# Attention value product with both V parts stationary at once, halves kept separately and summed on Pool, and `w_o` rows regrouped to match

A Trainium2 kernel in raw Bass, reviewed for correctness before it was run.

## The reference

~~~python
import jax, jax.numpy as jnp
from jax import lax
import numpy as np
D_MODEL = 1024
BATCH = 1
SEQ = 1024
DEPTH = 1
HEAD_DIM = 64
N_HEADS = 8
N_KV_HEADS = 2
GQA_GROUP = N_HEADS // N_KV_HEADS
ATTN_WIDTH = N_HEADS * HEAD_DIM
KV_WIDTH = N_KV_HEADS * HEAD_DIM
POOL_WIDTH = D_MODEL // 2
POOL_WINDOWS = (2, 4, 8, 16)
N_POOL_GROUPS = len(POOL_WINDOWS)
POOL_GROUP_DIM = POOL_WIDTH // N_POOL_GROUPS
MAX_POOL_WINDOW = max(POOL_WINDOWS)
IN_WIDTH = ATTN_WIDTH + 2 * KV_WIDTH + POOL_WIDTH
MIX_WIDTH = ATTN_WIDTH + POOL_WIDTH
WINDOW = 128
BLOCK = 128
ROT_DIM = HEAD_DIM // 4
ROPE_THETA = 500000.0
D_FF = 4 * D_MODEL
N_MOD = 6
EPS = 1e-6
MAX_START = 1024
kernel_name = "hybrid_swa_sink_pool_adaln_block"
def rms_norm(x, g):
    xf = x.astype(jnp.float32)
    y = xf * lax.rsqrt(jnp.mean(xf * xf, axis=-1, keepdims=True) + EPS)
    return (y * g.astype(jnp.float32)).astype(x.dtype)
def apply_partial_rope(x, cos, sin):
    half = ROT_DIM // 2
    x1 = x[..., :half]
    x2 = x[..., half:ROT_DIM]
    cos = cos.astype(x.dtype)
    sin = sin.astype(x.dtype)
    return jnp.concatenate([x1 * cos - x2 * sin, x2 * cos + x1 * sin, x[..., ROT_DIM:]], axis=-1)
def band_mask(n_blocks):
    n = jnp.arange(n_blocks)[:, None, None]
    i = jnp.arange(BLOCK)[None, :, None]
    j = jnp.arange(2 * BLOCK)[None, None, :]
    qpos = n * BLOCK + i
    kpos = (n - 1) * BLOCK + j
    return (kpos <= qpos) & (qpos - kpos < WINDOW) & (kpos >= 0)
def sliding_window_sink_attention(q, k, v, sinks):
    B, S = q.shape[0], q.shape[1]
    nb = S // BLOCK
    qb = q.reshape(B, nb, BLOCK, N_KV_HEADS, GQA_GROUP, HEAD_DIM)
    kb = k.reshape(B, nb, BLOCK, N_KV_HEADS, HEAD_DIM)
    vb = v.reshape(B, nb, BLOCK, N_KV_HEADS, HEAD_DIM)
    pad = ((0, 0), (1, 0), (0, 0), (0, 0), (0, 0))
    k_band = jnp.concatenate([jnp.pad(kb[:, :-1], pad), kb], axis=2)
    v_band = jnp.concatenate([jnp.pad(vb[:, :-1], pad), vb], axis=2)
    scores = jnp.einsum('bnqhgd,bnkhd->bnhgqk', qb, k_band).astype(jnp.float32)
    scores = scores * (HEAD_DIM ** -0.5)
    mask = band_mask(nb)[None, :, None, None]
    scores = jnp.where(mask, scores, jnp.float32(-1e30))
    sink = jnp.broadcast_to(sinks.astype(jnp.float32).reshape(1, 1, N_KV_HEADS, GQA_GROUP, 1, 1),
                            scores.shape[:-1] + (1,))
    probs = jax.nn.softmax(jnp.concatenate([scores, sink], axis=-1), axis=-1)[..., :-1]
    out = jnp.einsum('bnhgqk,bnkhd->bnqhgd', probs.astype(v.dtype), v_band)
    return out.reshape(B, S, ATTN_WIDTH)
def multiscale_pool(u):
    S = u.shape[1]
    uf = u.astype(jnp.float32)
    cs = jnp.cumsum(uf, axis=1)
    cs_pad = jnp.pad(cs, ((0, 0), (MAX_POOL_WINDOW, 0), (0, 0), (0, 0)))
    t = jnp.arange(S)
    means = []
    for g, w in enumerate(POOL_WINDOWS):
        win_sum = cs[:, :, g] - cs_pad[:, MAX_POOL_WINDOW - w:MAX_POOL_WINDOW - w + S, g]
        count = jnp.minimum(t + 1, w).astype(jnp.float32)[None, :, None]
        means.append(win_sum / count)
    mean = jnp.stack(means, axis=2)
    return (mean - uf).astype(u.dtype)
def setup_inputs(seed: int = 0) -> dict:
    key = jax.random.key(seed)
    ks = jax.random.split(key, 20)
    f32 = jnp.float32
    nrm = lambda k, shape, s: jax.random.normal(k, shape, f32) * s
    x = nrm(ks[0], (BATCH, SEQ, D_MODEL), 1.0)
    c = nrm(ks[1], (BATCH, D_MODEL), 1.0)
    start = jax.random.randint(ks[2], (BATCH, 1), 0, MAX_START, dtype=jnp.int32)
    positions = (start + jnp.arange(SEQ, dtype=jnp.int32)[None, :]).astype(jnp.int32)
    return {
        "x": x,
        "c": c,
        "positions": positions,
        "w_ada": nrm(ks[3], (DEPTH, D_MODEL, N_MOD * D_MODEL), 0.5 * D_MODEL ** -0.5),
        "b_ada": nrm(ks[4], (DEPTH, N_MOD * D_MODEL), 0.01),
        "norm1_g": 1.0 + nrm(ks[5], (DEPTH, D_MODEL), 0.05),
        "w_in": nrm(ks[6], (DEPTH, D_MODEL, IN_WIDTH), D_MODEL ** -0.5),
        "q_norm_g": 1.0 + nrm(ks[7], (DEPTH, HEAD_DIM), 0.05),
        "k_norm_g": 1.0 + nrm(ks[8], (DEPTH, HEAD_DIM), 0.05),
        "attn_sinks": nrm(ks[9], (DEPTH, N_HEADS), 0.5),
        "pool_w": nrm(ks[10], (DEPTH, N_POOL_GROUPS, POOL_GROUP_DIM, POOL_GROUP_DIM), POOL_GROUP_DIM ** -0.5),
        "pool_scale": 1.0 + nrm(ks[11], (DEPTH, POOL_WIDTH), 0.1),
        "w_o": nrm(ks[12], (DEPTH, MIX_WIDTH, D_MODEL), MIX_WIDTH ** -0.5),
        "norm2_g": 1.0 + nrm(ks[13], (DEPTH, D_MODEL), 0.05),
        "w_mlp_in": nrm(ks[14], (DEPTH, D_MODEL, D_FF), D_MODEL ** -0.5),
        "w_mlp_out": nrm(ks[15], (DEPTH, D_FF, D_MODEL), D_FF ** -0.5),
    }
def reference(x, c, positions, w_ada, b_ada, norm1_g, w_in, q_norm_g, k_norm_g, attn_sinks,
              pool_w, pool_scale, w_o, norm2_g, w_mlp_in, w_mlp_out):
    B, S, D = x.shape
    inv_freq = ROPE_THETA ** (-jnp.arange(0, ROT_DIM, 2, dtype=jnp.float32) / ROT_DIM)
    ang = positions.astype(jnp.float32)[..., None] * inv_freq
    cos, sin = jnp.cos(ang), jnp.sin(ang)
    cos_q, sin_q = cos[:, :, None, None, :], sin[:, :, None, None, :]
    cos_k, sin_k = cos[:, :, None, :], sin[:, :, None, :]
    c_act = jax.nn.silu(c)
    h_res = x
    for l in range(DEPTH):
        mod = (c_act @ w_ada[l] + b_ada[l])[:, None, :]
        sh1, sc1, g1, sh2, sc2, g2 = jnp.split(mod, N_MOD, axis=-1)
        h = rms_norm(h_res, norm1_g[l]) * (1.0 + sc1) + sh1
        proj = h @ w_in[l]
        q = proj[..., :ATTN_WIDTH].reshape(B, S, N_KV_HEADS, GQA_GROUP, HEAD_DIM)
        k = proj[..., ATTN_WIDTH:ATTN_WIDTH + KV_WIDTH].reshape(B, S, N_KV_HEADS, HEAD_DIM)
        v = proj[..., ATTN_WIDTH + KV_WIDTH:ATTN_WIDTH + 2 * KV_WIDTH].reshape(B, S, N_KV_HEADS, HEAD_DIM)
        u = proj[..., ATTN_WIDTH + 2 * KV_WIDTH:].reshape(B, S, N_POOL_GROUPS, POOL_GROUP_DIM)
        q = apply_partial_rope(rms_norm(q, q_norm_g[l]), cos_q, sin_q)
        k = apply_partial_rope(rms_norm(k, k_norm_g[l]), cos_k, sin_k)
        attn_out = sliding_window_sink_attention(q, k, v, attn_sinks[l])
        pooled = multiscale_pool(u)
        pool_out = jnp.einsum('bsgc,gcd->bsgd', pooled, pool_w[l])
        pool_out = pool_out.reshape(B, S, POOL_WIDTH) * pool_scale[l]
        mixed = jnp.concatenate([attn_out, pool_out], axis=-1) @ w_o[l]
        h_res = h_res + g1 * mixed
        h2 = rms_norm(h_res, norm2_g[l]) * (1.0 + sc2) + sh2
        ff = jnp.square(jax.nn.relu(h2 @ w_mlp_in[l])) @ w_mlp_out[l]
        h_res = h_res + g2 * ff
    return h_res
_drawn_inputs = setup_inputs
def setup_inputs(seed=0):
    import zlib
    import numpy as np
    out = dict(_drawn_inputs(seed))
    spreads = {}
    factors = {'b_ada': 3.505,
     'norm1_g': 5.162,
     'q_norm_g': 8.0,
     'k_norm_g': 8.0,
     'attn_sinks': 200.0,
     'pool_scale': 2.726,
     'norm2_g': 7.256}
    for name, (base, spread) in spreads.items():
        noise = np.random.default_rng([zlib.crc32(name.encode()), seed]).standard_normal(out[name].shape)
        drawn = base * np.exp(spread * noise) if base else spread * noise
        out[name] = __import__('jax').numpy.asarray(drawn.astype(out[name].dtype))
    for name, factor in factors.items():
        out[name] = (out[name] * factor).astype(out[name].dtype)
    return out
~~~

## The kernel before

This version passed the check below.

Parts that the change does not touch are left out, as marked.

~~~python
from contextlib import ExitStack
import concourse.bass as bass
import numpy as np
from concourse import mybir
P = 128
F32 = mybir.dt.float32
F32R = mybir.dt.float32r
BF16 = mybir.dt.bfloat16
I32 = mybir.dt.int32
ALU = mybir.AluOpType
ACT = mybir.ActivationFunctionType
AX_X = mybir.AxisListType.X
HEAD_DIM = 64
POOL_WINDOWS = (2, 4, 8, 16)
ROT_DIM = HEAD_DIM // 4
HALF = ROT_DIM // 2
ROPE_THETA = 500000.0
EPS = 1e-6
MAX_WINDOW = max(POOL_WINDOWS)
MASKED = -1e30
FB = 256
RING = 4
# ... lines 23 to 26 left out
ROUND_MAGIC = 12582912.0
PI_LIMIT = 3.1415925
def bcast(ap, axis, n):
    a = ap.unsqueeze(axis)
    shape = list(a.shape)
    shape[axis] = n
    return a.to_broadcast(shape)
def build(nc, x, c, positions, w_ada, b_ada, norm1_g, w_in, q_norm_g, k_norm_g, attn_sinks,
          pool_w, pool_scale, w_o, norm2_g, w_mlp_in, w_mlp_out, out):
    S, D = x.shape[1], x.shape[2]
    IN = w_in.shape[2]
    FF = w_mlp_in.shape[2]
    NH = attn_sinks.shape[1]
    PW = pool_scale.shape[1]
    AW = NH * HEAD_DIM
    KVW = (IN - AW - PW) // 2
    NKV = KVW // HEAD_DIM
    G = NH // NKV
    NP = pool_w.shape[1]
    NT = S // P
    KD = D // P
    NBLK = FF // FB
    NK = KD // 2
    HS = S // 2
    BAND = P + MAX_WINDOW
    NHD = NH + 2 * NKV
    QKV = AW + 2 * KVW
    SCALE = HEAD_DIM ** -0.5
# ... lines 55 to 62 left out
    with ExitStack() as ctx:
        def sem(name):
            return ctx.enter_context(nc.semaphore(name))
        def sb(name, shape, dt=F32):
            return ctx.enter_context(nc.sbuf_tensor(name, shape, dt))
        KB = 1024
        def over(name, shape, at, dt=F32):
            with ExitStack() as hold:
                if at:
                    hold.enter_context(nc.sbuf_tensor(name + "_below", [P, at // 4], F32))
                return hold.enter_context(nc.sbuf_tensor(name, shape, dt))
# ... lines 74 to 96 left out
        AT_SLOTS, AT_RAW, AT_ACC, AT_R, AT_H, AT_TOP = 0, 32 * KB, 48 * KB, 52 * KB, 132 * KB, 196 * KB
# ... lines 98 to 100 left out
        with ExitStack() as mix_ctx:
            mix_ctx.enter_context(nc.sbuf_tensor("below_mix", [P, AT_R // 4], F32))
            def mb(name, shape, dt=F32):
                return mix_ctx.enter_context(nc.sbuf_tensor(name, shape, dt))
# ... lines 105 to 141 left out
        TF = over("t_sums", [P, 3, NK, HS], AT_SLOTS)
        TL = over("t_sums_lo", [P, 3, NK, HS], AT_SLOTS, F32R)
        TH = over("t_sums_hi", [P, 3, NK, HS], AT_R + 36 * KB, F32R)
# ... lines 145 to 160 left out
        act_scr = nc.dram_tensor("act_scratch", [7, NBLK, P, HS], F32, kind="Internal").ap()
        x2_scr = nc.dram_tensor("x2_scratch", [NT, P, D], F32, kind="Internal").ap()
        psum = ctx.enter_context(nc.psum_tensor("psum", [P, 8, 512], F32))
# ... lines 164 to 172 left out
        EARLY = len(stream)
        WIDE = RING + NT
# ... lines 175 to 181 left out
        EARLY_USE = EARLY // WIDE + 1
        MLP_USE = EARLY_USE + (len(stream) - 4 - EARLY) // RING
        WO_POOL, WO_DVE = (0, 5, 6), (1, 2, 3, 4, 7)
        JOB_LOADS = (4, 4, 4, 3, 4, 4, 1, 0)
# ... lines 186 to 219 left out
        x_squared, x_root, x_scaled = sem("x_squared"), sem("x_root"), sem("x_scaled")
        x_turned = sem("x_turned")
        h_half, h_hi, h_lo = [sem("h_half0"), sem("h_half1")], sem("h_hi"), sem("h_lo")
        u_done, u_kept = sem("u_done"), sem("u_kept")
        band_done, pooled_kept, pout_done, pout_kept = sem("band_done"), sem("pooled_kept"), sem("pout_done"), sem("pout_kept")
        carry_added, carry_kept = sem("carry_added"), sem("carry_kept")
        q_done, kv_done = sem("q_done"), sem("kv_done")
        q_squared, kv_squared, qk_sums, qk_root = sem("q_squared"), sem("kv_squared"), sem("qk_sums"), sem("qk_root")
        q_gained, k_normed, qk_roped = sem("q_gained"), sem("k_normed"), sem("qk_roped")
        qk_turned, qk_hi, qk_lo = sem("qk_turned"), sem("qk_hi"), sem("qk_lo")
        v_hi, v_lo = sem("v_hi"), sem("v_lo")
        scored, max_ready, exped, den_ready, normed = (sem("scored"), sem("max_ready"), sem("exped"),
                                                       sem("den_ready"), sem("normed"))
        p_turned, pT_hi, pT_lo, pv_done, attn_kept = (sem("p_turned"), sem("pT_hi_ready"), sem("pT_lo_ready"),
                                                      sem("pv_done"), sem("attn_kept"))
        mix_hi, mix_lo = sem("mix_hi"), sem("mix_lo")
        wo_used = sem("wo_used")
        x2_gated = sem("x2_gated")
        x2_ready, x2_squared, x2_root, x2_scaled = sem("x2_ready"), sem("x2_squared"), sem("x2_root"), sem("x2_scaled")
        x2_turned, h2_hi, h2_lo, h2_lo_last = sem("x2_turned"), sem("h2_hi"), sem("h2_lo"), sem("h2_lo_last")
        h2_half = [sem("h2_half0"), sem("h2_half1")]
        g2_in = sem("g2_in")
        act_relu, act_kept = sem("act_relu"), sem("act_kept")
        x2_kept = [sem("x2_kept0"), sem("x2_kept1"), sem("x2_kept2")]
        t_made, t4_made, t3_made, t_hi, t_lo = sem("t_made"), sem("t4_made"), sem("t3_made"), sem("t_hi"), sem("t_lo")
        head_hi, head_lo_pool, head_lo_dve = sem("head_hi"), sem("head_lo_pool"), sem("head_lo_dve")
        head_done, head_relu, head_kept, head_mixed = sem("head_done"), sem("head_relu"), sem("head_kept"), sem("head_mixed")
        w1_summed, w1_hi, w1_lo = sem("w1_summed"), sem("w1_hi"), sem("w1_lo")
        up_done, first_kept, c11_relu, c11_kept, up_mixed = (sem("up_done"), sem("first_kept"), sem("c11_relu"),
                                                             sem("c11_kept"), sem("up_mixed"))
        act_stored = [sem(f"act_stored{q}") for q in range(7)]
        raw2_in = [sem(f"raw2_in{j}") for j in range(RAWS2)]
        w2_summed, op2_hi, op2_lo_pool, op2_lo_dve = sem("w2_summed"), sem("op2_hi"), sem("op2_lo_pool"), sem("op2_lo_dve")
        step_done, tile_done = sem("step_done"), sem("tile_done")
        y_first, y_mixed = sem("y_first_kept"), sem("y_mixed")
        xq_in = [sem("xq_in0"), sem("xq_in1")]
        out_quad = [sem("out_quad0"), sem("out_quad1"), sem("out_quad2")]
        own = {e: sem(f"own_{e}") for e in ("act", "dve", "pool")}
        block = ctx.enter_context(nc.Block())
        def hT(t):
            return (hT1[:, 0, :, :], hT1[:, 1, :, :]) if t == 1 else (hTh, hTl)
        def rq(t):
            return rqs[:, NHD_ROOTS * (t % 3):NHD_ROOTS * (t % 3) + NHD_ROOTS]
        def xT_banks(t):
            return banks({0: 6, 1: 4, 2: 4}.get(t, 1))
        def attn_bank(i, kv):
            return bank(7) if kv == 0 and i < NT - 2 else bank(0)
        def p_blocks(i, kv, blk=None):
            if blk is None:
                blk = 0 if i == 0 else 1
            return (kv if i == 0 else 2 * (2 * i + kv) - 2) + blk + 1
        NHD_ROOTS = NH + NKV
        QUADS = ("A11", "A22", "A12", "S1", "S3", "S2", "S4")
        QUAD_OF = {"P1": "A11", "P2": "A12", "P3": "S4", "P4": "A22", "P5": "S1", "P6": "S2", "P7": "S3"}
        HEAD = 2
        HEAD_HI = ((0, "A11"), (0, "A12"), (0, "A21"), (0, "A22"), (1, "A11"), (1, "A21"), (1, "A12"), (1, "A22"))
        HEAD_SUMS = ((0, "C11"), (0, "C21"), (1, "C11"), (1, "C21"), "B12", (0, "C12"), (0, "C22"), (1, "C12"), (1, "C22"))
        HEAD_OUT = tuple((b, c_) for b in range(2) for c_ in ("C11", "C21", "C12", "C22"))
        HEAD_BANK = {(0, "C11"): 0, (0, "C21"): 6, (1, "C11"): 7, (1, "C21"): 4, (0, "C12"): 1, (0, "C22"): 2,
                     (1, "C12"): 3, (1, "C22"): 5}
        HEAD_QUAD = {"C11": "A11", "C21": "A12", "C12": "S1", "C22": "A22"}
        UP_NEXT = ("P1", "P5", "P6", "P2", "P7", "P4", "P3")
        MIX = ("U2", "U3", "C22", "C21", "C12", "S3", "S1", "S2", "S4")
        SQUARES = ("A22", "A12", "A21")
        W1_SUMS = ("S1", "S2", "S3", "S4")
        DOWN = ("P1", "P6", "P2", "P7", "P5", "P4", "P3")
        W2_LOADS = {"P1": ("B11",), "P6": ("B22", "B12", "B11"), "P2": ("B21",), "P7": (), "P5": ("B12", "B11"),
                    "P4": ("B11", "B21"), "P3": ("B22",)}
        STEPS = len(DOWN) * NBLK
        LAST = 4
        AHEAD = 9
        Y_STEPS = ([("U2", j) for j in range(4)] + [(n, j) for j in range(4) for n in ("Y11g", "Y11")]
# ... lines 292 to 294 left out
        Y_COUNT = {what: n + 1 for n, what in enumerate(Y_STEPS)}
# ... lines 296 to 340 left out
        POOL_STEPS = (0, 2, 4)
# ... lines 342 to 408 left out
        ANG = NT * HALF
        @block.sync
        def _(sp):
# ... lines 412 to 428 left out
            sp.dma_start(poolw[:, :, :], pool_w[0].rearrange("g c d -> c g d")).then_inc(params_in, 16)
            sp.dma_start(gqk[:, 0, :], q_norm_g.to_broadcast([P, HEAD_DIM])).then_inc(params_in, 16)
            sp.dma_start(gqk[:, 1, :], k_norm_g.to_broadcast([P, HEAD_DIM])).then_inc(params_in, 16)
            sp.dma_start(sink, attn_sinks.to_broadcast([P, NH])).then_inc(params_in, 16)
            for t in range(NT):
# ... lines 434 to 437 left out
            def keep_x2(i):
                sp.wait_ge(x2_ready, i + 1)
                sp.dma_start(x2_scr[i], slots[:, i, :]).then_inc(x2_kept[x2_part(i)], 16)
            for n in range(place[("wo", 0)], len(stream)):
                kind, k = stream[n]
# ... lines 443 to 485 left out
            def load_step(n):
# ... lines 487 to 495 left out
                for j, quad in enumerate(W2_LOADS[name]):
                    i, h = int(quad[1]) - 1, int(quad[2]) - 1
                    sp.dma_start(raw2[s][:, 1 + j, :], w2[f, i, :, HS * h:HS * h + HS]).then_inc(raw2_in[s], 16)
            def load_x2(part, first, h):
                for j in range(4):
                    sp.dma_start(xq[:, part, j, :], x2_scr[first + j, :, HS * h:HS * h + HS]).then_inc(xq_in[part], 16)
            def store_out(part, first, h, name):
                for j in range(4):
                    sp.wait_ge(y_mixed, Y_COUNT[name, j])
# ... lines 505 to 564 left out
        def _(act):
            act.wait_ge(c_in, 16)
            nc.scalar.activation(ctmp, cin, ACT.Exp, scale=-1.0).then_inc(exp_c, 1)
            act.dma_start(rows[0:48, :], b_ada[0].rearrange("(j p) -> j p", p=P)).then_inc(rows_in, 16)
            act.dma_start(rows[48:56, :], norm1_g[0].rearrange("(j p) -> j p", p=P)).then_inc(rows_in, 16)
            act.dma_start(rows[56:64, :], norm2_g[0].rearrange("(j p) -> j p", p=P)).then_inc(rows_in, 16)
            act.dma_start(posi[64:72, :], positions[0].rearrange("(j p) -> j p", p=P)).then_inc(rows_in, 16)
            def square_x(t):
# ... lines 573 to 599 left out
            def hi_wu(j):
                a = landed(act, ("wu", j))
                nc.scalar.copy(wih[:, 2 * j:2 * j + 2, QKV:IN], a.rearrange("p (k n) -> p k n", k=2)).then_inc(wu_hi, 1)
            def hi_wqkv(k):
                a = landed(act, ("wqkv", k))
                nc.scalar.copy(wih[:, k, 0:QKV], a[:, 0:QKV]).then_inc(wqkv_hi, 1)
            square_x(0)
            square_x(1)
# ... lines 608 to 617 left out
                hi_wqkv(k)
            make_h_half(1)
            hi_wqkv(5)
            hi_h(1, 0)
            hi_wqkv(6)
            hi_wqkv(7)
            hi_h(1, 1)
            def hi_pT(i, kv):
                act.wait_ge(p_turned, 2 * i + kv + 1)
                if i >= 1:
                    act.wait_ge(pv_done, 2 * i + kv - 1)
                for blk in range(1 if i == 0 else 2):
                    nc.scalar.copy(pTh[:, kv, blk, :, :].rearrange("p h q -> p (h q)"), bank(4 + blk)).then_inc(pT_hi, 1)
            def keep_attn(i, kv):
                act.wait_ge(pv_done, 2 * i + kv + 1)
                o = attn_bank(i, kv).rearrange("p (m e q) -> p m e q", e=2, q=P)
                dst = slots[:, i, :].rearrange("p (m q) -> p m q", q=P)
                for e in range(2):
                    ins = nc.scalar.copy(dst[64 * e:64 * e + 64, 2 * kv:2 * kv + 2, :], o[0:64, :, e, :])
                ins.then_inc(attn_kept, 1)
            def exps(i, kv):
                act.wait_ge(max_ready, 2 * i + kv + 1)
                w = P if i == 0 else 2 * P
                for h in range(G):
                    hh = kv * G + h
                    nc.scalar.activation(pr[:, kv, h, 0:w], pr[:, kv, h, 0:w], ACT.Exp,
                                         bias=negm[:, hh:hh + 1], scale=rq(i)[:, hh:hh + 1], accum_out=den[:, hh:hh + 1])
                nc.scalar.activation(es[:, kv * G:kv * G + G], earg[:, kv * G:kv * G + G], ACT.Exp).then_inc(exped, 1)
            def normalise(i, kv):
                act.wait_ge(den_ready, 2 * i + kv + 1)
                w = P if i == 0 else 2 * P
                for h in range(G):
                    ins = nc.scalar.activation(pr[:, kv, h, 0:w], pr[:, kv, h, 0:w], ACT.Copy,
                                               scale=rden[:, kv * G + h:kv * G + h + 1])
# ... lines 652 to 655 left out
                    act.wait_ge(scored, 2 * i)
                for e in range(2):
                    r = slice(64 * e, 64 * e + 64)
                    nc.scalar.copy(qT[r, :, :].rearrange("p (m e) q -> p m e q", e=2)[:, :, e, :],
                                   bank(1)[r, :].rearrange("p (m q) -> p m q", q=P))
                nc.scalar.copy(kT[:, :, 0, i % 2, :],
                               psum[:, 2, 0:NKV * P].rearrange("p (g n) -> p g n", g=NKV)).then_inc(qk_hi, 1)
            def keep_pout(i):
                act.wait_ge(pout_done, i + 1)
                nc.scalar.copy(slots[:, i, D - PW:D], bank(7)).then_inc(pout_kept, 1)
            def hi_wo(k):
                a = landed(act, ("wo", k))
                nc.scalar.copy(woh[:, k, :], a).then_inc(wo_hi, 1)
            def hi_mix(i, h):
                if h == 0:
                    act.wait_ge(attn_kept, 2 * i + 2)
                else:
                    act.wait_ge(pout_kept, i + 1)
                if i >= 1:
                    act.wait_ge(wo_used, 2 * (i - 1) + h + 1)
                nc.scalar.copy(mTh[:, 4 * h:4 * h + 4, :],
                               slots[:, i, 512 * h:512 * h + 512].rearrange("p (k n) -> p k n", n=P)).then_inc(mix_hi, 1)
            def keep_u(t):
                act.wait_ge(u_done, t + 1)
                if t >= 2:
                    act.wait_ge(band_done, t - 1)
                nc.scalar.copy(usb[:, t % 2, :], bank(0)).then_inc(u_kept, 1)
            def square_q(t):
                act.wait_ge(q_done, t + 1)
                if t >= 1:
                    act.wait_ge(qk_sums, t)
                nc.scalar.activation(squares[:, 0:AW], bank(6), ACT.Square).then_inc(q_squared, 1)
            def square_kv(t):
                act.wait_ge(kv_done, t + 1)
                if t >= 1:
                    act.wait_ge(qk_sums, t)
                nc.scalar.activation(squares[:, AW:AW + KVW], psum[:, 3, 0:KVW], ACT.Square).then_inc(kv_squared, 1)
            def hi_v(t):
                if t >= 4:
# ... lines 695 to 766 left out
            def scale_x2(i):
                act.wait_ge(x2_root, i + 1)
                nc.scalar.activation(hx[:, :], slots[:, i, :], ACT.Copy, scale=r2[:, i:i + 1]).then_inc(x2_scaled, 1)
            def hi_h2(i, h):
                act.wait_ge(h2_half[h], i + 1)
                nc.scalar.copy(h2T[:, i, 0, 4 * h:4 * h + 4, :], h2F[:, i, 1, 4 * h:4 * h + 4, :]).then_inc(h2_hi, 1)
            def make_h2_half(i):
                act.wait_ge(x2_turned, 2 * i + 2)
# ... lines 775 to 779 left out
            def hi_head(b, quad):
                if (b, quad) == (0, "A21"):
                    act.wait_ge(wo_used, 2 * NT)
                landed(act, ("w1", 2 * b + int(quad[2]) - 1))
                nc.scalar.copy(head_op(b, quad)[:, 0, :, :], w1_quad(b, quad)).then_inc(head_hi, 1)
            def hi_t(x):
                if x == 2:
                    act.wait_ge(t4_made, 1)
                else:
                    act.wait_ge(t_made, 2 * NK)
                nc.scalar.copy(TH[:, x, :, :], TF[:, x, :, :]).then_inc(t_hi, 1)
            def hi_t3():
                act.wait_ge(t3_made, 1)
                nc.scalar.copy(h2T[:, NK:NT, 0, 0:NK, :], h2F[:, NK:NT, 1, 0:NK, :]).then_inc(t_hi, 1)
            def keep_head(b, c_):
                n, quad = head_out(b, c_), HEAD_QUAD[c_]
# ... lines 796 to 842 left out
            def hi_w1(b, name):
# ... lines 844 to 858 left out
                else:
                    w1_landed(act, b, 0 if quad == "A11" else 1)
                nc.scalar.copy(w1op[:, w1_slot(b, name), 0, :, :], w1_quad(b, quad)).then_inc(w1_hi, 1)
            def keep_first(b):
                act.wait_ge(up_done, up_count(b, "P1"))
                if b == HEAD:
                    act.wait_ge(x2_kept[1], 48)
                else:
                    act.wait_ge(up_mixed, mix_count(b - 1, "U3"))
                nc.scalar.copy(upt[:, 0, :], bank(4 * (b % 2))).then_inc(first_kept, 1)
            def keep_c11(b):
                act.wait_ge(up_done, up_count(b, "P2"))
# ... lines 871 to 887 left out
            def hi_step(n):
# ... lines 889 to 896 left out
                if step_name(n) == "P7":
                    nc.scalar.copy(o[:, 0, 0, :], r[:, 0, :])
                    nc.scalar.copy(o[:, 0, 1, :], chain[:, n % NBLK, :]).then_inc(op2_hi, 1)
                else:
                    nc.scalar.copy(o[:, 0, :, :], r[:, 0:2, :]).then_inc(op2_hi, 1)
            for i in range(3, NT):
                if i + 1 < NT:
# ... lines 904 to 961 left out
            for n in range(5, STEPS):
                hi_step(n)
                if n == NBLK + 4:
                    for j in range(4):
                        act.wait_ge(tile_done, 4 * (NBLK - 1) + j + 1)
                        nc.scalar.copy(yR[:, j, :], bank(j)).then_inc(y_first, 1)
        @block.vector
        def _(dve):
# ... lines 970 to 1250 left out
            def make_x2(i):
                dve.wait_ge(wo_used, 2 * i + 2)
                v.tensor_tensor(slots[:, i, :], banks(1 if i % 2 else 6), g1b[:, :], ALU.mult).then_inc(x2_gated, 1)
                a = landed(dve, ("x", i))
                dve.wait_ge(x2_gated, i + 1)
                v.tensor_tensor(slots[:, i, :], slots[:, i, :], a, ALU.add).then_inc(x2_ready, 1)
            def add_g2(k):
                if k == 0:
# ... lines 1259 to 1517 left out
        def _(pool):
# ... lines 1519 to 1524 left out
            own_p.step(g.memset(mhalf, -0.5))
            pool.wait_ge(ident_made, 2)
            own_p.step(g.memset(mask[:, 0:2 * P], 0.0))
            own_p.wait()
# ... lines 1529 to 1542 left out
            def less_token(i, n):
                return g.tensor_tensor(band[:, i, 0:n], band[:, i, 0:n], ident[:, 0:n], ALU.subtract)
            def root(dst, src, n, done):
                own_p.step(g.tensor_scalar(dst, src, 1.0 / n, EPS, ALU.mult, ALU.add))
                own_p.wait()
                g.tensor_tensor(dst, dst, mhalf[:, 0:dst.shape[1]], ALU.pow).then_inc(done, 1)
            own_p.step(g.memset(band[:, :, P:BAND], 0.0))
            for i, w in enumerate(POOL_WINDOWS):
                own_p.step(g.memset(band[:, i, 0:P], 1.0 / w))
            own_p.wait()
            for i, w in enumerate(POOL_WINDOWS):
                if i == NP - 1:
                    pool.wait_ge(x_squared, 2)
                    root(rx[:, 0:2], ssx[:, 0:2], D, x_root)
                for s in range(w - 1):
# ... lines 1558 to 1564 left out
                band_of(i, band[:, i, P:BAND], P)
            own_p.step(g.tensor_copy(small[:, 200:201], small[:, 164:165]))
            pool.wait_ge(own["pool"], own_p.n)
            g.tensor_copy(small[:, 201:202], small[:, 164:165]).then_inc(consts_made, 1)
            def normalise_last(i, kv):
                pool.wait_ge(den_ready, 2 * i + kv + 1)
                r = slice(kv * G, kv * G + G)
                g.tensor_tensor(pr[:, kv, :, :], pr[:, kv, :, :], bcast(rden[:, r], 2, 2 * P), ALU.mult).then_inc(normed, 1)
            def root_x(t):
                pool.wait_ge(x_squared, t + 1)
                root(rx[:, t:t + 1], ssx[:, t:t + 1], D, x_root)
            def lo_wo(k):
                pool.wait_ge(wo_hi, k + 1)
                g.tensor_tensor(wol[:, k, :], piece_at(place[("wo", k)]), woh[:, k, :].bitcast(F32),
                                ALU.subtract).then_inc(wo_lo_pool, 1)
            for t in range(NT):
                if t == 1:
                    root_x(3)
                elif 3 <= t and t + 1 < NT:
                    root_x(t + 1)
                pool.wait_ge(qk_sums, t + 1)
                if t >= 1:
                    pool.wait_ge(k_normed, t)
                root(rq(t), ssq, HEAD_DIM, qk_root)
                if t == 0:
                    root_x(2)
                    pool.wait_ge(params_in, 16 * 5)
                if t == NT - 1:
                    lo_wo(0)
                pool.wait_ge(k_normed, t + 1)
                if t == 0:
                    pool.wait_ge(trig_ready, 4)
                part = qkn[:, :, 0:ROT_DIM].rearrange("p h (a f) -> p h a f", a=2)
                for j in range(2):
                    own_p.step(g.tensor_tensor(rot[:, j, :, :, :], part, bcast(trig[:, t, 2 * j:2 * j + 2, :], 1, NHD),
                                               ALU.mult))
                own_p.wait()
                own_p.step(g.tensor_tensor(part[:, :, 0, :], rot[:, 0, :, 0, :], rot[:, 0, :, 1, :], ALU.subtract))
                g.tensor_tensor(part[:, :, 1, :], rot[:, 1, :, 0, :], rot[:, 1, :, 1, :], ALU.add).then_inc(qk_roped, 1)
                if t == 0:
                    pool.wait_ge(band_done, 1)
                    for i, w in enumerate(POOL_WINDOWS):
                        own_p.step(g.memset(band[:, i, 0:w], 1.0 / w))
                        own_p.wait()
                        band_of(i, band[:, i, 0:w], 0)
                        if i + 1 < NP:
                            own_p.step(less_token(i, w))
                            own_p.wait()
                    less_token(NP - 1, POOL_WINDOWS[-1]).then_inc(consts_made, 1)
            def root_x2(i):
                pool.wait_ge(x2_squared, i + 1)
                root(r2[:, i:i + 1], ss2[:, i:i + 1], D, x2_root)
            def lo_h2(i, h):
                pool.wait_ge(h2_hi, 2 * i + h + 1)
                if i >= NK:
                    pool.wait_ge(t_made, 2 * (i - NK) + 2)
                g.tensor_tensor(h2T[:, i, 1, 4 * h:4 * h + 4, :], h2F[:, i, 1, 4 * h:4 * h + 4, :],
                                h2T[:, i, 0, 4 * h:4 * h + 4, :].bitcast(F32), ALU.subtract).then_inc(h2_lo, 1)
            normalise_last(NT - 2, 0)
            lo_wo(5)
            lo_wo(6)
            normalise_last(NT - 2, 1)
            root_x2(0)
            normalise_last(NT - 1, 0)
            lo_h2(0, 0)
# ... lines 1630 to 1635 left out
            def sum_w1(b):
                for j in range(2):
                    w1_landed(pool, b, j)
                if b == HEAD:
                    pool.wait_ge(wo_used, 2 * NT)
                    pool.wait_ge(x2_turned, 2 * NT)
                else:
                    pool.wait_ge(w1_lo, 7 * kept_count(b - 1))
                q = {name: w1_quad(b, name) for name in ("A11", "A12", "A21", "A22", "S1", "S2", "S3", "S4")}
                g.tensor_tensor(q["S1"], q["A21"], q["A22"], ALU.add).then_inc(w1_summed, 1)
                pool.wait_ge(w1_summed, 4 * (b - HEAD) + 1)
                g.tensor_tensor(q["S2"], q["S1"], q["A11"], ALU.subtract).then_inc(w1_summed, 1)
                g.tensor_tensor(q["S3"], q["A11"], q["A21"], ALU.subtract).then_inc(w1_summed, 1)
                pool.wait_ge(w1_summed, 4 * (b - HEAD) + 3)
                g.tensor_tensor(q["S4"], q["A12"], q["S2"], ALU.subtract).then_inc(w1_summed, 1)
            def lo_w1(b, name):
                pool.wait_ge(w1_hi, up_count(b, name))
                o, quad = w1op[:, w1_slot(b, name), :, :, :], w1_quad(b, QUAD_OF[name])
                g.tensor_tensor(o[:, 1, :, :], quad, o[:, 0, :, :].bitcast(F32), ALU.subtract).then_inc(w1_lo, 1)
            def lo_step(n):
                pool.wait_ge(op2_hi, n + 1)
                o, r = op2[n % OPS2], raw2[n % RAWS2]
                if step_name(n) == "P7":
# ... lines 1659 to 1663 left out
            def lo_head(quad):
                pool.wait_ge(head_hi, HEAD_HI.index((0, quad)) + 1)
                o = head_op(0, quad)
                g.tensor_tensor(o[:, 1, :, :], w1_quad(0, quad), o[:, 0, :, :].bitcast(F32),
# ... lines 1668 to 1687 left out
        def _(pe):
            mm = nc.tensor.matmul
            def tr(o, i, rows_=P):
                return nc.tensor.transpose(o, i, ident[0:rows_, 0:rows_])
            def three(o, wh, wl, ah, al, first, last, adds=False):
                mm(o, wh, ah, start=first, stop=False, skip_group_check=adds)
                mm(o, wh, al, start=False, stop=False, skip_group_check=adds)
# ... lines 1695 to 1705 left out
            def turn_sums(o, sums):
                for k in range(o.shape[1] // P):
                    ins = tr(o[:, k * P:(k + 1) * P], sums[:, k * P:(k + 1) * P])
                return ins
            def project(o, a, b, t, u=False):
                for k in range(KD):
                    if u and k % 4 == 0:
# ... lines 1713 to 1718 left out
                    ins = three(o, h[:, k, :], l[:, k, :], wih[:, k, a:b], wil[:, k, a:b], k == 0, k == KD - 1)
                return ins
            def turn_p(i, kv):
                pe.wait_ge(normed, 2 * i + kv + 1)
                if kv:
                    pe.wait_ge(pT_lo, p_blocks(i, 0))
                else:
                    pe.wait_ge(max_ready, 2 * i + 2)
                for blk in range(1 if i == 0 else 2):
                    for h in range(G):
                        ins = tr(psum[:, 4 + blk, h * P:(h + 1) * P], pr[:, kv, h, blk * P:(blk + 1) * P])
                ins.then_inc(p_turned, 1)
            def attend(i, kv):
                pe.wait_ge(v_lo, i + 1)
                blocks = 1 if i == 0 else 2
                o = attn_bank(i, kv)[0:HEAD_DIM, :]
                for blk in range(blocks):
                    pe.wait_ge(pT_hi, p_blocks(i, kv, blk))
                    s = (i if blk == i % 2 else i - 1) % 4
                    hi, lo = (a[:, kv, blk, :, :].rearrange("p h q -> p (h q)") for a in (pTh, pTl))
                    mm(o, vv[:, s, kv, 0, :], hi, start=blk == 0, stop=False)
                    mm(o, vv[:, s, kv, 1, :], hi, start=False, stop=False)
                    pe.wait_ge(pT_lo, p_blocks(i, kv, blk))
                    ins = mm(o, vv[:, s, kv, 0, :], lo, start=False, stop=blk == blocks - 1)
                ins.then_inc(pv_done, 1)
            def score(i, kv):
                if kv:
                    pe.wait_ge(max_ready, 2 * i + 1)
                elif i >= 1:
                    pe.wait_ge(pT_lo, p_blocks(i - 1, 1))
                else:
                    pe.wait_ge(h_half[1], 3)
                for h in range(G):
                    w = P if i == 0 else 2 * P
                    o = psum[:, 4 + h // 2, (h % 2) * 256:(h % 2) * 256 + w]
                    for a in range(2):
# ... lines 1755 to 1760 left out
            def project_u(t):
                if t >= 1:
                    pe.wait_ge(u_kept, t)
                if t >= 3:
                    pe.wait_ge(attn_kept, 2 * (t - 2))
                project(bank(0), QKV, IN, t, u=True).then_inc(u_done, 1)
            def pool_out(i):
# ... lines 1768 to 1774 left out
                if i >= 2:
                    pe.wait_ge(attn_kept, 2 * (i - 2) + 1)
                for j in range(NP):
                    ins = mm(psum[:, 7, j * P:(j + 1) * P], poolw[:, j, :], pooledT[:, j * P:(j + 1) * P],
# ... lines 1779 to 1805 left out
            pe.wait_ge(posf_ready, 1)
            tr(psum[:, 4, 0:72], rows[0:72, :], 72).then_inc(rows_turned, 1)
            pe.wait_ge(mod_summed, KD)
            for k in range(KD):
# ... lines 1810 to 1824 left out
            project_u(0)
            project(bank(6), 0, AW, 0).then_inc(q_done, 1)
            project(psum[:, 3, 0:2 * KVW], AW, QKV, 0).then_inc(kv_done, 1)
            project_u(1)
            pool_windows(0)
            turn_x(2)
            pe.wait_ge(q_gained, 1)
            project(bank(6), 0, AW, 1).then_inc(q_done, 1)
            pool_out(0)
            pe.wait_ge(v_lo, 1)
            project(psum[:, 3, 0:2 * KVW], AW, QKV, 1).then_inc(kv_done, 1)
            turn_qk(0)
            project_u(2)
# ... lines 1838 to 1840 left out
            for t in range(2, NT):
# ... lines 1842 to 1855 left out
                pe.wait_ge(q_gained, t)
                project(bank(6), 0, AW, t).then_inc(q_done, 1)
                if t == 2:
                    for h in range(2):
# ... lines 1860 to 1865 left out
                pe.wait_ge(v_lo, t)
                project(psum[:, 3, 0:2 * KVW], AW, QKV, t).then_inc(kv_done, 1)
                turn_p(t - 2, 1)
                pe.wait_ge(pout_kept, t)
# ... lines 1870 to 1898 left out
            def turn_x2(i, h):
# ... lines 1900 to 1903 left out
                elif h == 1:
                    pe.wait_ge(pT_lo, p_blocks(NT - 1, 1))
                    pe.wait_ge(h2_half[1], i)
                elif i >= 1:
# ... lines 1908 to 1920 left out
            def attend_late(i, kv):
                pe.wait_ge(attn_kept, 2 * i + kv)
                attend(i, kv)
            project_out(0, 0)
# ... lines 1925 to 1969 left out
            def up_product(b, name):
# ... lines 1971 to 1999 left out
                ins.then_inc(up_done, 1)
            def head_half(b, c_, quad, tokens, kk, first, last):
                head_lo_made(pe, b, quad)
                w, o = head_op(b, quad), bank(HEAD_BANK[b, c_]).rearrange("p (i s) -> p i s", s=P)
# ... lines 2004 to 2007 left out
            early, late = slice(0, NK), slice(NK, NT)
            pe.wait_ge(attn_kept, 2 * NT)
            pe.wait_ge(h2_lo, 2 * NK)
            for b in range(2):
                for c_ in ("C11", "C21"):
# ... lines 2013 to 2015 left out
                    head_half(b, c_, "A" + c_[1] + "1", early, 0, True, False)
                    head_half(b, c_, "A" + c_[1] + "2", early, NK, False, True).then_inc(head_done, 1)
                if b == 0:
                    turn_x2(NT - 1, 0)
# ... lines 2020 to 2033 left out
            for b in range(HEAD, NBLK):
                for name in UP_NEXT:
                    up_product(b, name)
                    n = b - HEAD - KD - 1
                    if n in (0, 1) and name == "P6":
                        at = 3 if b % 2 else 7
                        pe.wait_ge(job_summed, 32)
                        pe.wait_ge(up_mixed, mix_count(b - 1, "C21"))
                        mm(bank(at), ones[:, :], acc[:, HS * n:HS * n + HS], start=True, stop=True).then_inc(mod_turned, 1)
            def down_tile(n, j):
                name, p, f = step_name(n), n // NBLK, n % NBLK
# ... lines 2045 to 2055 left out
                    elif name == "P2":
                        pe.wait_ge(y_first, j + 1)
                    else:
                        pe.wait_ge(y_mixed, Y_COUNT[{"P7": "U2", "P5": "Y11g", "P4": "U3", "P3": "E"}[name], j])
                cut = slice(j * P, (j + 1) * P)
                three(bank(first + j), o[:, 0, 0, cut], o[:, 1, 0, cut], o[:, 0, 1, :], o[:, 1, 1, :],
                      fresh and f == 0, f == NBLK - 1, not fresh).then_inc(tile_done, 1)
            for n in range(STEPS - LAST):
                for j in range(4):
                    down_tile(n, j)
            for j in range(4):
                for n in range(STEPS - LAST, STEPS):
                    down_tile(n, j)
_INS = ["x", "c", "positions", "w_ada", "b_ada", "norm1_g", "w_in", "q_norm_g", "k_norm_g", "attn_sinks",
        "pool_w", "pool_scale", "w_o", "norm2_g", "w_mlp_in", "w_mlp_out"]
def kernel(**inputs):
    import concourse.bacc as bacc
    from concourse.bass_utils import run_bass_kernel_spmd
    nc = bacc.Bacc("TRN2", target_bir_lowering=False, num_devices=1)
    arrays, args = {}, []
    for name in _INS:
        a = np.ascontiguousarray(inputs[name])
        arrays[f"in_{name}"] = a
        args.append(nc.dram_tensor(f"in_{name}", a.shape, mybir.dt.from_np(a.dtype), kind="ExternalInput").ap())
    shape = inputs["x"].shape
    result = nc.dram_tensor("out_0", shape, F32, kind="ExternalOutput").ap()
    build(nc, *args, result)
    r = run_bass_kernel_spmd(nc, [arrays], core_ids=[0])
    return r.results[0]["out_0"]
~~~

## The change

For tiles 0 to NT-3 the attention output is computed with V's high and low parts side by side as one 128-column stationary operand. Each key block then takes two matmuls instead of three, and all 128 output partitions are used. ACT copies the upper 64 rows into the tile's own slot and the lower 64 rows into the next tile's still unused slot, and Pool adds the two under a new semaphore `attn_added`. The kept layout becomes one KV group per partition half, so the host permutes the attention rows of `w_o` to match.

~~~diff
--- before.py
+++ after.py
@@ -231,8 +231,9 @@
         scored, max_ready, exped, den_ready, normed = (sem("scored"), sem("max_ready"), sem("exped"),
                                                        sem("den_ready"), sem("normed"))
         p_turned, pT_hi, pT_lo, pv_done, attn_kept = (sem("p_turned"), sem("pT_hi_ready"), sem("pT_lo_ready"),
                                                       sem("pv_done"), sem("attn_kept"))
+        attn_added = sem("attn_added")
         mix_hi, mix_lo = sem("mix_hi"), sem("mix_lo")
         wo_used = sem("wo_used")
         x2_gated = sem("x2_gated")
         x2_ready, x2_squared, x2_root, x2_scaled = sem("x2_ready"), sem("x2_squared"), sem("x2_root"), sem("x2_scaled")
@@ -261,8 +262,10 @@
         def rq(t):
             return rqs[:, NHD_ROOTS * (t % 3):NHD_ROOTS * (t % 3) + NHD_ROOTS]
         def xT_banks(t):
             return banks({0: 6, 1: 4, 2: 4}.get(t, 1))
+        def in_halves(i):
+            return i < NT - 2
         def attn_bank(i, kv):
             return bank(7) if kv == 0 and i < NT - 2 else bank(0)
         def p_blocks(i, kv, blk=None):
             if blk is None:
@@ -629,12 +632,14 @@
                 for blk in range(1 if i == 0 else 2):
                     nc.scalar.copy(pTh[:, kv, blk, :, :].rearrange("p h q -> p (h q)"), bank(4 + blk)).then_inc(pT_hi, 1)
             def keep_attn(i, kv):
                 act.wait_ge(pv_done, 2 * i + kv + 1)
-                o = attn_bank(i, kv).rearrange("p (m e q) -> p m e q", e=2, q=P)
-                dst = slots[:, i, :].rearrange("p (m q) -> p m q", q=P)
-                for e in range(2):
-                    ins = nc.scalar.copy(dst[64 * e:64 * e + 64, 2 * kv:2 * kv + 2, :], o[0:64, :, e, :])
+                o, d = attn_bank(i, kv), slice(HEAD_DIM * kv, HEAD_DIM * kv + HEAD_DIM)
+                ins = nc.scalar.copy(slots[d, i, 0:AW], o[0:HEAD_DIM, :])
+                if in_halves(i):
+                    if i >= 1:
+                        act.wait_ge(attn_added, i)
+                    ins = nc.scalar.copy(slots[d, i + 1, 0:AW], o[HEAD_DIM:P, :])
                 ins.then_inc(attn_kept, 1)
             def exps(i, kv):
                 act.wait_ge(max_ready, 2 * i + kv + 1)
                 w = P if i == 0 else 2 * P
@@ -667,9 +672,12 @@
                 a = landed(act, ("wo", k))
                 nc.scalar.copy(woh[:, k, :], a).then_inc(wo_hi, 1)
             def hi_mix(i, h):
                 if h == 0:
-                    act.wait_ge(attn_kept, 2 * i + 2)
+                    if in_halves(i):
+                        act.wait_ge(attn_added, i + 1)
+                    else:
+                        act.wait_ge(attn_kept, 2 * i + 2)
                 else:
                     act.wait_ge(pout_kept, i + 1)
                 if i >= 1:
                     act.wait_ge(wo_used, 2 * (i - 1) + h + 1)
@@ -1576,8 +1584,11 @@
             def lo_wo(k):
                 pool.wait_ge(wo_hi, k + 1)
                 g.tensor_tensor(wol[:, k, :], piece_at(place[("wo", k)]), woh[:, k, :].bitcast(F32),
                                 ALU.subtract).then_inc(wo_lo_pool, 1)
+            def add_halves(i):
+                pool.wait_ge(attn_kept, 2 * i + 2)
+                g.tensor_tensor(slots[:, i, 0:AW], slots[:, i, 0:AW], slots[:, i + 1, 0:AW], ALU.add).then_inc(attn_added, 1)
             for t in range(NT):
                 if t == 1:
                     root_x(3)
                 elif 3 <= t and t + 1 < NT:
@@ -1610,8 +1621,10 @@
                         if i + 1 < NP:
                             own_p.step(less_token(i, w))
                             own_p.wait()
                     less_token(NP - 1, POOL_WINDOWS[-1]).then_inc(consts_made, 1)
+                if t >= 2:
+                    add_halves(t - 2)
             def root_x2(i):
                 pool.wait_ge(x2_squared, i + 1)
                 root(r2[:, i:i + 1], ss2[:, i:i + 1], D, x2_root)
             def lo_h2(i, h):
@@ -1730,13 +1743,19 @@
                 ins.then_inc(p_turned, 1)
             def attend(i, kv):
                 pe.wait_ge(v_lo, i + 1)
                 blocks = 1 if i == 0 else 2
-                o = attn_bank(i, kv)[0:HEAD_DIM, :]
+                o = attn_bank(i, kv) if in_halves(i) else attn_bank(i, kv)[0:HEAD_DIM, :]
                 for blk in range(blocks):
                     pe.wait_ge(pT_hi, p_blocks(i, kv, blk))
                     s = (i if blk == i % 2 else i - 1) % 4
                     hi, lo = (a[:, kv, blk, :, :].rearrange("p h q -> p (h q)") for a in (pTh, pTl))
+                    if in_halves(i):
+                        v2 = vv[:, s, kv, :, :].rearrange("p h d -> p (h d)")
+                        mm(o, v2, hi, start=blk == 0, stop=False)
+                        pe.wait_ge(pT_lo, p_blocks(i, kv, blk))
+                        ins = mm(o, v2, lo, start=False, stop=blk == blocks - 1)
+                        continue
                     mm(o, vv[:, s, kv, 0, :], hi, start=blk == 0, stop=False)
                     mm(o, vv[:, s, kv, 1, :], hi, start=False, stop=False)
                     pe.wait_ge(pT_lo, p_blocks(i, kv, blk))
                     ins = mm(o, vv[:, s, kv, 0, :], lo, start=False, stop=blk == blocks - 1)
@@ -2067,15 +2086,21 @@
                 for n in range(STEPS - LAST, STEPS):
                     down_tile(n, j)
 _INS = ["x", "c", "positions", "w_ada", "b_ada", "norm1_g", "w_in", "q_norm_g", "k_norm_g", "attn_sinks",
         "pool_w", "pool_scale", "w_o", "norm2_g", "w_mlp_in", "w_mlp_out"]
+def by_groups(w):
+    a = np.asarray(w)
+    depth, rows, cols = a.shape
+    attn = rows // 2
+    first = a[:, :attn].reshape(depth, 2, attn // (2 * HEAD_DIM), HEAD_DIM, cols).swapaxes(1, 2)
+    return np.concatenate([first.reshape(depth, attn, cols), a[:, attn:]], axis=1)
 def kernel(**inputs):
     import concourse.bacc as bacc
     from concourse.bass_utils import run_bass_kernel_spmd
     nc = bacc.Bacc("TRN2", target_bir_lowering=False, num_devices=1)
     arrays, args = {}, []
     for name in _INS:
-        a = np.ascontiguousarray(inputs[name])
+        a = np.ascontiguousarray(by_groups(inputs[name]) if name == "w_o" else inputs[name])
         arrays[f"in_{name}"] = a
         args.append(nc.dram_tensor(f"in_{name}", a.shape, mybir.dt.from_np(a.dtype), kind="ExternalInput").ap())
     shape = inputs["x"].shape
     result = nc.dram_tensor("out_0", shape, F32, kind="ExternalOutput").ap()
~~~

## The check

The check is the build for the chip, then a run in the instruction-level simulator with its race detector on. The run must end, and the outputs must be finite and agree with the reference within bounds. The ways it can end:

A. it passes
B. a data race: two accesses to the same memory (SBUF, PSUM or DRAM) that nothing orders, a PSUM bank conflict among them
C. a semaphore race: a wait that different increments can meet, or an increment or clear that is not ordered with a wait and can change what the wait sees
D. deadlock or hang: instructions wait on each other for ever, whether the build finds the cycle, the simulator stops, or the run times out
E. NaN or inf turns up in an output or on the way
F. wrong values: finite, but they differ from the reference by more than the check allows
G. a read of memory that was never written or still holds another tile's data, or an access out of bounds
H. the build refuses the kernel: no space, an operand or instruction that the hardware rules do not allow, or a check of the builder such as low-precision accumulation
I. the chip stops the program with an error

## The review, before the run

**Layout.** `keep_attn` puts head 4·kv+h, dimension d at partition 64·kv+d, column block h. Chunk h of `w_o` must therefore hold old row kv·256+h·64+d at new row h·128+kv·64+d. `by_groups` reshapes 512 rows to (2, 4, 64) and swaps to (4, 2, 64), which is exactly that. Tiles NT-2 and NT-1 use the same layout through the first copy. Safe.

**Matmul.** `v2` is [128 keys, 128], and `o` is one bank of 512 fp32 over 128 partitions. Rows 0–63 get v_hi·(p_hi+p_lo) and rows 64–127 get v_lo·(p_hi+p_lo). `start=blk == 0` and the closing `stop` are right for one block and for two. The sum adds only the small lo·lo term. Banks 0 and 7 were already guarded as whole banks, because U and the pool output fill them. Safe.

**Counts.** `attn_kept` still rises once per `(i, kv)`, so the old waits keep their meaning. `attn_added` rises six times, for tiles 0..5, from Pool alone. `hi_mix(i, 0)` waits for i+1, or for 2i+2 on `attn_kept` in the last two tiles. Safe.

**Scratch before tile i.** Slot i+1 columns 0:512 are written one tile earlier than before. The staged input weights are split into `wih` and `wil` for the projections that precede this attention. `keep_pout` writes only columns 512:1024. Both KV halves are written before `add_halves(i)` passes `attn_kept >= 2*i + 2`, so nothing uninitialised is read.

**Scratch after tile i-1 (least trusted).** `add_halves(i-1)` reads `slots[:, i, 0:AW]` as tile i-1's low half. The next writer of those bytes is the first copy of `keep_attn(i, 0)`: `ins = nc.scalar.copy(slots[d, i, 0:AW], o[0:HEAD_DIM, :])`. The guard `act.wait_ge(attn_added, i)` comes after that copy, in front of the write to slot i+1, which `add_halves(i-1)` never touches. The guard covers kv=1, since ACT has passed it by then, but not kv=0.

Other edges might order the pair:
- The copy waits `pv_done >= 2*i + 1`. Behind that stand P, V and the rope of tile i.
- Pool issues `qk_roped` for tiles i and i+1 before `add_halves(i-1)`, which ends Pool trip i+1. Those increments prove nothing about the add.
- For i = 1..4, Pool's next trip begins with `root_x(i+3)`. If its scaling or turn precedes the attention on ACT or PE, it orders the pair by accident. Those lines are not shown.
- For i = 5 there is no such root, because `t + 1 < NT` fails at t = 7. Pool's later trip-7 products ahead of `add_halves(5)` are the root and rope of tile 7 and `lo_wo(0)`. Nothing visible makes the attention of tile 5 wait for them.
- A chain through the reuse of a `wo` staging slot would need ACT to take a late `wo` piece before this keep, which seems unlikely.
- Tile 6 is safe without a guard. Its `normalise_last(NT - 2, 0)` runs on Pool after `add_halves(5)` and feeds `normed`, then `turn_p`, then `pv_done`.

With real numbers: at i = 5, Pool's read of partitions 0–63 of slot 5 in `add_halves(4)` and ACT's write of `slots[0:64, 5, 0:512]` have no shown edge between them. The add probably finishes a trip earlier in time, so values may well be right. An ordering-based race detector would still object.

**Deadlock.** Pool now blocks at the end of trip t until `keep_attn(t-2, 1)`. Its next work, `root_x(t+2)`, must not be needed on ACT before that keep. `project_u(t+1)` already waits for the same keep, so this looks fine, but ACT's hidden order leaves some doubt.

**Build rules.** ACT moves data between 64-partition halves as before. Pool reads and writes only SBUF. One semaphore is added. No objection.

Chances: A 24, B 61, C 1, D 8, E 0, F 3, G 1, H 2, I 0.
Forecast: B

## The result

The version failed with a data race.

~~~text
RaceCondition: Single-core race (core 0)
WRITE(slots) without proper synchronization with prior op READ(slots) which is Pool instruction #146, but this WRITE is only synchronized with Pool instructions through #145.
Prior Instruction I-5120 :  PL TensorTensor wait:S[attn_kept]>=10 out=[dt.float32@slots_set+4096:[[8192, 128], [1, 512]]] in=[dt.float32@slots_set+4096:[[8192, 128], [1, 512]], dt.float32@slots_set+5120:[[8192, 128], [1, 512]]] op=AluOpType.add  update:S[attn_added]++1
Current Instruction I-1557 : ACT TensorCopy wait:S[pv_done]>=11 out=[dt.float32@slots_set+5120:[[8192, 64], [1, 512]]] in=[dt.float32@psum_set+3584:[[4096, 64], [1, 512]]] 
~~~

## The repair

A later version passed the same check. Against the failing version:

~~~diff
--- before.py
+++ after.py
@@ -628,22 +628,22 @@
             def hi_pT(i, kv):
                 act.wait_ge(p_turned, 2 * i + kv + 1)
                 if i >= 1:
                     act.wait_ge(pv_done, 2 * i + kv - 1)
                 for blk in range(1 if i == 0 else 2):
                     nc.scalar.copy(pTh[:, kv, blk, :, :].rearrange("p h q -> p (h q)"), bank(4 + blk)).then_inc(pT_hi, 1)
             def keep_attn(i, kv):
                 act.wait_ge(pv_done, 2 * i + kv + 1)
                 o, d = attn_bank(i, kv), slice(HEAD_DIM * kv, HEAD_DIM * kv + HEAD_DIM)
+                if 1 <= i <= NT - 2:
+                    act.wait_ge(attn_added, i)
                 ins = nc.scalar.copy(slots[d, i, 0:AW], o[0:HEAD_DIM, :])
                 if in_halves(i):
-                    if i >= 1:
-                        act.wait_ge(attn_added, i)
                     ins = nc.scalar.copy(slots[d, i + 1, 0:AW], o[HEAD_DIM:P, :])
                 ins.then_inc(attn_kept, 1)
             def exps(i, kv):
                 act.wait_ge(max_ready, 2 * i + kv + 1)
                 w = P if i == 0 else 2 * P
                 for h in range(G):
                     hh = kv * G + h
                     nc.scalar.activation(pr[:, kv, h, 0:w], pr[:, kv, h, 0:w], ACT.Exp,
                                          bias=negm[:, hh:hh + 1], scale=rq(i)[:, hh:hh + 1], accum_out=den[:, hh:hh + 1])
~~~

## Why

**Which two instructions.** The message names a Pool `TensorTensor` that waits for `attn_kept` at 10. In `add_halves(i)` the wait is `2 * i + 2`, so i = 4. Its operands agree: with 1024 columns per slot, it reads offsets 4096 and 5120, which are slots 4 and 5. The read of slot 5 fetches tile 4's low half.

The other instruction is an ACT copy that waits for `pv_done` at 11. In `keep_attn(i, kv)` the wait is `2 * i + kv + 1`, which gives 11 for i = 5, kv = 0. It writes 64 partitions at offset 5120 and reads PSUM offset 3584 = 7·512, bank 7, which is what `attn_bank(5, 0)` returns. It is therefore the copy

`ins = nc.scalar.copy(slots[d, i, 0:AW], o[0:HEAD_DIM, :])`

**Why nothing orders them.** The change lends slot i+1 to tile i, so slot 5 first holds tile 4's low half and then tile 5's own result. ACT may write the result only after Pool has read the low half. `add_halves(4)` reports that read as the fifth increment of `attn_added`.

The wait for that value exists, `act.wait_ge(attn_added, i)` with i = 5. It stands after the copy into slot 5 and before the copy into slot 6, which `add_halves(4)` does not touch. The first copy at kv = 0 thus runs with no wait on the add. At kv = 1 ACT has already passed the wait.

**"Through #145".** `add_halves(4)` ends Pool trip t = 6. The Pool instruction issued just before it is the last rope addition, which increments `qk_roped`. ACT is ordered with Pool up to the instruction before the add, and that fits a chain through this increment. The message does not name the chain, and the lines that would carry it are left out.

**The repair.** It moves the wait ahead of the first copy and widens its condition to `if 1 <= i <= NT - 2:`. At i = 5, ACT now waits for five adds before writing slot 5, so the missing edge really exists. This is a cure, not a silenced check. The wait can be met: `add_halves(i-1)` needs `attn_kept` at 2·i, which ACT has already raised by then, and the later version ran to its end.

The bounds match the slots that are lent. Slots 1 to 6 serve as scratch for tiles 0 to 5. Slot 0 and slot 7 never do.

Removing the nested `if i >= 1` takes away nothing, because the moved wait still precedes the second copy. No other line of the failing version changed. The two-matmul product, `by_groups` and `hi_mix` had no part in the fault, and `add_halves`, whose read is the other side of the race, stayed as it was.

**Not settled.** The report names only tile 5. Whether tiles 1 to 4 were ordered by other edges is not shown. Tile 6 had no wait either, but Pool issues `normalise_last(NT - 2, 0)` after `add_halves(5)`, and that step feeds `normed`, `turn_p` and `pv_done`. Its new wait is probably redundant. A repair with `i < NT - 2` as the upper bound is not run.

## On a chip

The hazard is real on a chip: the Trainium skill's page "Trainium Architecture — The Big Picture" says the engines run in parallel and synchronise only through semaphores, and by the tool message nothing holds the ACT copy back until the Pool read is done. If ACT came first, 64 partitions of tile 4's attention would get tile 5's high-part result added in place of their own low-part term. Whether real timing would ever bring that order about is not shown; in the simulator the read came first.

## The review in hindsight

The forecast was right, down to the pair of instructions, the tile and the KV half. The deciding step was to ask which write the new wait protects: "The guard `act.wait_ge(attn_added, i)` comes after that copy, in front of the write to slot i+1, which `add_halves(i-1)` never touches."

The second useful step was to look for other edges that might order the pair, tile by tile. The review noted that `qk_roped` is raised before the add and so "prove[s] nothing about the add". That agrees with the tool's one-instruction shortfall. It also noted that `root_x` runs out at t = 7, which left tile 5 as the most exposed, and tile 5 is the one reported.

Its statement that tile 6 needs no guard is neither confirmed nor refuted, since the repair guards tile 6 as well. No real flaw shows in the review.

## What to carry to other kernels

When a buffer's next owner lends it out as scratch, find the first write that the owner makes to it on each engine or DMA queue, and check that a wait for the scratch reader stands in front of each such write. A wait on the right semaphore with the right count still protects nothing that is issued before it. An increment from an earlier instruction of the same engine does not cover a later read on that engine, so check on which side of the read each such increment falls. Derive the wait's loop bounds from which slots are lent, not from which trips do the borrowing.
